# A change to a kernel

A Trainium2 kernel in Tile for eight cores. Each change is traced through the code before it is run; then its result is given, and at the end why.

## The inputs

From the reference program:

~~~python
D_MODEL = 1024
BATCH = 1
SEQ = 256
DEPTH = 2
N_MIXERS = 2
S5_GROUP = 16
S5_GROUPS = D_MODEL // S5_GROUP
S5_STATE = 64
HEAD_DIM = 64
N_HEADS = D_MODEL // HEAD_DIM
D_ATTN = N_HEADS * HEAD_DIM
DILATED_PAIRS = ((128, 1), (512, 4), (2048, 16))
N_DIL_GROUPS = len(DILATED_PAIRS)
ATTN_BLOCK = 128
N_BUCKETS = 32
MAX_DISTANCE = 2048
D_FF = ((8 * D_MODEL // 3 + 127) // 128) * 128
N_EXPERTS = 8
TOP_K = 2
D_FF_EXPERT = 7 * D_MODEL // 2
N_S5_LAYERS = (DEPTH + 1) // 2
N_ATTN_LAYERS = DEPTH // 2
DEEPNORM_ALPHA = (2 * DEPTH) ** 0.25
DEEPNORM_BETA = (8 * DEPTH) ** -0.25
LN_EPS = 1e-5
NEG_INF = -1e30
kernel_name = 'hybrid_s5_dilated_attn_moe_deepnorm'
~~~

The reference program's inputs, by name, type and shape, before any split over the cores:

~~~text
x: bfloat16 [1, 256, 1024]
s5_w_in: bfloat16 [1, 1024, 1024]
s5_a_re: bfloat16 [1, 64, 64]
s5_a_im: bfloat16 [1, 64, 64]
s5_log_dt: bfloat16 [1, 64]
s5_b_re: bfloat16 [1, 64, 64, 16]
s5_b_im: bfloat16 [1, 64, 64, 16]
s5_c_re: bfloat16 [1, 64, 16, 64]
s5_c_im: bfloat16 [1, 64, 16, 64]
s5_d: bfloat16 [1, 1024]
s5_w_glu: bfloat16 [1, 1024, 2048]
attn_w_qkv: bfloat16 [1, 1024, 9216]
attn_w_o: bfloat16 [1, 1024, 1024]
rel_bias: bfloat16 [32, 16]
ffn_w1: bfloat16 [1, 1024, 2816]
ffn_w3: bfloat16 [1, 1024, 2816]
ffn_w2: bfloat16 [1, 2816, 1024]
moe_w_router: bfloat16 [1, 1024, 8]
moe_w1: bfloat16 [1, 8, 1024, 3584]
moe_w3: bfloat16 [1, 8, 1024, 3584]
moe_w2: bfloat16 [1, 8, 3584, 1024]
ln_g: bfloat16 [2, 2, 1024]
ln_b: bfloat16 [2, 2, 1024]
~~~

## The kernel

This version passes the check below. Parts that the changes do not touch are left out, as marked.

~~~python
import math
import numpy as np
import ml_dtypes
import concourse.bass as bass
from concourse import mybir
bf = mybir.dt.bfloat16
f32 = mybir.dt.float32
i32 = mybir.dt.int32
DepSync = mybir.DependencyClass.Sync
DepReason = mybir.DependencyReason.DATA
DependencyInfo = mybir.DependencyInfo
ACT = mybir.ActivationFunctionType
ALU = mybir.AluOpType
AX = mybir.AxisListType
ALPHA = 4 ** 0.25
EPS = 1e-5
NEG = -1e30
DIL = (1, 4, 16)
def input_shard_spec():
    A = ("core_a", "core_b", "hbm")
    B = ("core_a", "core_b")
    return {
# ... lines 23 to 41 left out
def _bucket(d):
    d = np.maximum(d, 0)
    large = 16 + (np.log(np.maximum(d, 1) / 16) / math.log(2048 / 16) * 16).astype(np.int64)
    large = np.minimum(large, 31)
    return np.where(d < 16, d, large).astype(np.int32)
def _consts():
    p = np.arange(128)
    ident = np.eye(128)
# ... lines 50 to 65 left out
def _onehot():
    m = np.arange(384)
    d = 255 - m
    oh = np.zeros((33, 3, 384))
    for g, dil in enumerate(DIL):
        ok = (d >= 0) & (d % dil == 0)
        if dil == 1:
            ok &= d <= 128
        b = _bucket(np.maximum(d, 0))
        oh[b[ok], g, m[ok]] = 1
        oh[32, g, ~ok] = NEG
    return oh.reshape(33, 1152).astype(ml_dtypes.bfloat16)
def kernel(tc, ins, outs):
    nc = tc.nc
    ET = mybir.EngineType
    G = [list(range(8))]
    V, SC, GP, PE = nc.vector, nc.scalar, nc.gpsimd, nc.tensor
    R1, R3, R2, RP, END = 0, 57344, 114688, 172032, 211456
    with tc.sbuf_pool(name="arena", bufs=1) as A, tc.psum_pool(name="ps", bufs=1) as PS, \
            tc.manual_schedule(engines={ET.SP, ET.PE, ET.Activation, ET.DVE}):
        off = {}
        class Region:
            def __init__(self, lo, hi):
                self.at, self.hi = lo, hi
            def __call__(self, shape, dt, name, n=1):
                off[name] = self.at
                size = (int(np.prod(shape[1:])) * (2 if dt == bf else 4) + 31) // 32 * 32
                out = []
                for i in range(n):
                    assert self.at + size <= self.hi, (name, self.at, size, self.hi)
                    out.append(A.tile(shape, dt, name="%s%d" % (name, i), offset=self.at))
                    self.at += size
                return out if n > 1 else out[0]
        def bank(name):
            return PS.tile([128, 512], f32, name=name, tag="a", bufs=3)
        def bbank(name):
            return PS.tile([128, 1024], bf, name=name, tag="a", bufs=3)
        def wide(name):
            return PS.tile([128, 1024], f32, name=name, tag="w", bufs=2)
        def exchange(dst, src, pat, kind):
            with tc.collective(replica_groups=G, shared_outs=[dst], sems=1) as cc:
                (r,) = cc.sems
                n = cc.remote_dma_broadcast_einops(dst, src, remote_sem=r, **{kind: pat})
                cc.wait_inc(r, n, acquire=[dst])
        def ag(dst, src):
            exchange(dst, src, "R p f -> S p R f", "repeat")
        def ag_rows(dst, src):
            exchange(dst, src, "R a b d -> S (R a) b d", "repeat")
        def a2a(dst, src):
            exchange(dst, src, "R p S c -> S p R c", "rearrange")
        chain = []
        def load(out, in_, depth=4):
            i = nc.sync.dma_start(out=out, in_=in_)
            if len(chain) >= depth:
                tc.add_manual_dep(i.ins, chain[-depth].ins.name, DependencyInfo(DepSync, DepReason))
            chain.append(i)
        flat_ = lambda t: t[:].rearrange("p k t -> p (k t)")
        def stt(out, a, s, b, op0=ALU.mult, op1=ALU.add):
            V.scalar_tensor_tensor(out, a, s, b, op0, op1)
        S1, S3, S2, SP_ = Region(R1, R3), Region(R3, R2), Region(R2, RP), Region(RP, END)
        pid_s = nc.sync.partition_id()
# ... lines 127 to 133 left out
        SC.dma_start(out=a4[:, 0], in_=ins["s5_a_re"][0].rearrange("(j g) p -> (g p) j", j=4))
# ... lines 135 to 141 left out
        ident, iota = cst[:, 0:128], cst[:, 128:384]
# ... lines 143 to 173 left out
        def warm(n):
            scratch = PS.tile([128, 512], f32, name="scratch", tag="d", bufs=1)
            for _ in range(n):
                PE.matmul(scratch[:, 0:384], ident, cst[:, 0:384], start=True, stop=True)
        MAGIC = 12582912.0
        T = lambda n: S1([128, 4], f32, n)
# ... lines 180 to 183 left out
        TB = S3([128, 4, 3, 256], bf, "TB")
# ... lines 185 to 188 left out
        BT = S3([128, 8, 128], bf, "BT")
        CT = S3([128, 4, 128], bf, "CT")
        CN = S3([128, 4, 128], bf, "CN")
# ... lines 192 to 197 left out
        def table_ops(j):
            return [lambda: V.tensor_scalar(rt[j][:], iota, fr[:, j:j + 1], None, ALU.mult),
                    lambda: V.tensor_scalar(rk[j][:], rt[j][:], MAGIC, -MAGIC, ALU.add, ALU.add),
                    lambda: V.tensor_sub(rt[j][:], rt[j][:], rk[j][:])]
        def table_act(j):
            SC.activation(rk[j][:], rt[j][:], ACT.Abs)
            SC.activation(TB[:, j, 2], rt[j][:], ACT.Sin, scale=2 * math.pi)
            SC.activation(TB[:, j, 1], rk[j][:], ACT.Sin, scale=-2 * math.pi, bias=hpi[:])
            SC.activation(TB[:, j, 0], rt[j][:], ACT.Sin, scale=-2 * math.pi)
        def window(j):
            t = TB[:, j, 0]
            return bass.AP(tensor=t.tensor, offset=t.offset, ap=[list(t.ap[0]), [256, 2], [256, 2], [1, 256]])
        def xhalf(a):
            px = bbank("px")
            for k in range(8):
                PE.transpose(px[:, k * 128:(k + 1) * 128], xin[a][:, k * 128:(k + 1) * 128], ident)
            SC.copy(xT[:, :, a * 128:(a + 1) * 128], px[:].rearrange("p (k t) -> p k t", k=8))
        SC.preload_act_table_set("natural_log_exp_and_others")
        SC.activation(dt[:], l4[:], ACT.Exp)
# ... lines 217 to 227 left out
        to = [o for j in range(4) for o in table_ops(j)]
# ... lines 229 to 236 left out
        qib = qi[:].unsqueeze(2).to_broadcast([128, 4, 16])
        qo = [lambda: V.tensor_mul(s2[:], sh1[:], sh1[:]),
              lambda: V.tensor_mul(abi[:], mag[:], sn1[:]),
              lambda: V.tensor_scalar(cs[:], s2[:], -2.0, 1.0, ALU.mult, ALU.add),
              lambda: V.tensor_mul(t4[:], abi[:], lim),
              lambda: V.tensor_mul(abr[:], mag[:], cs[:]),
              lambda: V.tensor_mul(t2[:], abi[:], lre[:]),
              lambda: stt(t3[:], abr[:], -1.0, lre[:], ALU.add, ALU.mult),
              lambda: stt(t1[:], abr[:], -1.0, lim, ALU.add, ALU.mult),
              lambda: V.tensor_add(qr[:], t3[:], t4[:]),
              lambda: V.tensor_sub(qi[:], t2[:], t1[:]),
              lambda: V.tensor_mul(qr[:], qr[:], den[:]),
              lambda: V.tensor_mul(qi[:], qi[:], den[:]),
              lambda: V.tensor_mul(b1[0][:], bri[:, 0], qrb),
              lambda: V.tensor_mul(b1[1][:], bri[:, 1], qib),
              lambda: V.tensor_mul(b1[2][:], bri[:, 1], qrb),
              lambda: V.tensor_mul(b1[3][:], bri[:, 0], qib),
              lambda: V.tensor_sub(bb[:, 0], b1[0][:], b1[1][:]),
              lambda: V.tensor_add(bb[:, 1], b1[2][:], b1[3][:])]
        to[3]()
        for i in range(9):
# ... lines 258 to 261 left out
        for c in range(2):
            for eng, j0 in ((V, 0), (GP, 2)):
                eng.tensor_mul(bblk[:, c, j0:j0 + 2], bb[:, c, j0:j0 + 2].unsqueeze(2).to_broadcast([128, 2, 8, 16]),
                               mskb[:, j0:j0 + 2].unsqueeze(3).to_broadcast([128, 2, 8, 16]))
        for o in to[9:]:
            o()
        V.tensor_copy(dskf[:], dsk[:])
        V.tensor_scalar(dd[:], ident, dskf[:], None, ALU.mult)
        for c in range(2):
            GP.tensor_mul(cblk[:, c], cri[:, c].unsqueeze(1).to_broadcast([128, 8, 64]),
                          mskc.unsqueeze(2).to_broadcast([128, 8, 64]))
        pu = wide("pu")
        for k in range(8):
            PE.matmul(pu[:, 0:256], win[:, k], xT[:, k], start=(k == 0), stop=(k == 7))
        SC.copy(uT[:], pu[:, 0:256])
        table_act(1)
        pb1 = bbank("pb1")
        for i in range(8):
            PE.transpose(pb1[:, i * 128:(i + 1) * 128], bblk[:, i % 2, i // 2].rearrange("p g c -> p (g c)"), ident)
        for c in range(2):
            V.tensor_copy(BT[:, c * 4:c * 4 + 4].rearrange("p a b -> p (a b)"), pb1[:, c * 512:(c + 1) * 512])
        py = wide("py")
        bu = S3([128, 2, 256], bf, "bu", 4)
        M = S3([128, 2, 2, 256], bf, "M", 2)
        g_ = S3([128, 2, 256], bf, "g_", 4)
        P_ = S3([128, 2, 2, 256], bf, "P_", 4)
        def bu_mm(j):
            pj = bank("pj")
            PE.matmul(pj[:, 0:256], BT[:, 2 * j], uT[:], start=True, stop=True)
            PE.matmul(pj[:, 256:512], BT[:, 2 * j + 1], uT[:], start=True, stop=True)
            SC.copy(bu[j][:].rearrange("p a b -> p (a b)"), pj[:])
        pvs = {}
        def pre(j):
            V.tensor_mul(M[j % 2][:], window(j), bu[j][:].unsqueeze(1).to_broadcast([128, 2, 2, 256]))
            pvs[j] = bank("pv")
            for x_ in range(2):
                PE.matmul(pvs[j][:], ident, M[j % 2][:, :, x_], start=(x_ == 0), stop=(x_ == 1))
        def scan(j):
            mb_ = mag[:, j:j + 1].to_broadcast([128, 256])
            for o in range(2):
                V.tensor_tensor_scan(g_[j][:, o], mb_, pvs[j][:, o * 256:(o + 1) * 256], 0.0, ALU.mult, ALU.add)
        def post(j):
            (V if j >= 3 else GP).tensor_mul(P_[j][:], window(j), g_[j][:].unsqueeze(1).to_broadcast([128, 2, 2, 256]))
        def cmm(j):
            for o, w_ in ((0, CT), (1, CN)):
                for x_ in range(2):
                    PE.matmul(py[:, 0:256], w_[:, j], P_[j][:, o, x_], start=False, stop=(j == 3 and o == 1 and x_ == 1))
        bu_mm(0)
        bu_mm(1)
        pre(0)
        pt = bbank("pt_ln")
        PE.transpose(pt[:, 0:64], lnrow[:], ident[0:64, 0:64])
        lnf = SP_([128, 2, 4, 8], f32, "lnf")
        bv = S1([2, 1152], bf, "bv")
        pb = wide("pbias")
        pbs = (pb[0:2, 0:384], pb[0:2, 512:896], PS.tile([128, 512], f32, name="pbc", tag="d", bufs=1)[0:2, 0:384])
        for g in range(3):
            PE.matmul(pbs[g], rb[:], oh[:, g * 384:(g + 1) * 384], start=True, stop=True)
        table_act(2)
        SC.copy(lnf[:].rearrange("p a b c -> p (a b c)"), pt[:, 0:64])
        bu_mm(2)
        pre(1)
        scan(0)
        post(0)
        bu_mm(3)
        table_act(3)
        scan(1)
        post(1)
        pre(2)
        pre(3)
        pc1 = bbank("pc1")
        for i in range(8):
            PE.transpose(pc1[:, i * 128:(i + 1) * 128], cblk[:, i // 4, (i % 4) * 2:(i % 4) * 2 + 2].rearrange("p g c -> p (g c)"), ident)
        SC.copy(CT[:].rearrange("p b c -> p (b c)"), pc1[:, 0:512])
        SC.activation(CN[:].rearrange("p b c -> p (b c)"), pc1[:, 512:1024], ACT.Copy, scale=-1.0)
        for g in range(3):
            SC.copy(bv[:, g * 384:(g + 1) * 384], pbs[g])
        SC.preload_act_table_set("gelu_apprx_tanh_and_others")
        PE.matmul(py[:, 0:256], dd[:], uT[:], start=True, stop=False)
        scan(2)
        post(2)
        cmm(0)
        cmm(1)
        warm(6)
        scan(3)
        post(3)
        cmm(2)
        cmm(3)
        gT = S3([128, 256], bf, "gT")
        SC.activation(gT[:], py[:, 0:256], ACT.Gelu_apprx_tanh)
        XT = SP_([128, 8, 256], bf, "XT", 2)
        gA = XT[0]
        ag(gA[:], gT[:])
        SC.preload_act_table_set("silu_and_others")
        res0 = SP_([128, 8, 32], bf, "res0")
        V.tensor_copy(res0[:], xT[:, :, bass.ds(pid_v * 32, 32)])
        bscr = nc.dram_tensor("bscr", [2, 3, 384], bf)
        bm = SP_([128, 6, 256], bf, "bm")
        wglu = S3([128, 8, 256], bf, "wglu")
        load(wglu[:], ins["s5_w_glu"][0].rearrange("(k p) c -> p k c", p=128))
        wqkv = S2([128, 8, 9, 128], bf, "wqkv")
        wo = S2([128, 1024], bf, "wo")
        qz = S2([128, 3, 2, 256], bf, "qz")
        kT = S2([128, 3, 256], bf, "kT")
        vz = S2([128, 2, 3, 2, 128], bf, "vz")
        pp = S2([128, 768], bf, "pp", 2)
        pT = S2([128, 6, 128], bf, "pT", 2)
        dg = S2([128, 128], bf, "dg", 4)
        oT = S2([128, 256], bf, "oT")
        assert S2.at <= R2 + 37376
        F2 = Region(R2 + 37376, RP)
        fw1 = F2([128, 8, 352], bf, "fw1")
        fw3 = F2([128, 8, 352], bf, "fw3")
        fw2 = F2([128, 3, 1024], bf, "fw2")
        hid = F2([128, 3, 256], bf, "hid")
        fsl = F2([128, 256], bf, "fsl")
        x2c = Region(R2 + 37376, RP)([128, 8, 256], bf, "x2c")
        for k in (0, 4):
            load(fw1[:, k:k + 4], ins["ffn_w1"][0, k * 128:(k + 4) * 128].rearrange("(k p) f -> p k f", p=128))
        for k in (0, 4):
            load(fw3[:, k:k + 4], ins["ffn_w3"][0, k * 128:(k + 4) * 128].rearrange("(k p) f -> p k f", p=128))
        load(fw2[:, 0:2], ins["ffn_w2"][0, 0:256].rearrange("(k p) f -> p k f", p=128))
        load(fw2[0:96, 2], ins["ffn_w2"][0, 256:352])
        wq = ins["attn_w_qkv"][0].rearrange("(k p) (i c) -> p k i c", p=128, i=9)
        for i in range(9):
            load(wqkv[:, :, i, :], wq[:, :, i, bass.ds(pid_s * 128, 128)])
            if i == 5:
                nc.sync.dma_start(out=bscr[:].rearrange("h g m -> h (g m)"), in_=bv[:])
        load(wo[:], ins["attn_w_o"][0])
        bsrc = bscr[0, 0]
        nc.sync.dma_start(out=bm[:], in_=bass.AP(tensor=bsrc.tensor, offset=bsrc.offset, ap=[[1, 128], [384, 6], [1, 256]]))
        w2 = {}
        def load_w2s(which):
            for i in which:
                w2[i] = Region(R2 + i * 7168, RP)([128, 7, 512], bf, "w2_%d_" % i)
                load_w2(i, w2[i])
        def load_w(w_, nm):
            for e in range(2):
                for k in range(8):
                    for c in range(2):
                        load(w_[e][k][:, c * 896:(c + 1) * 896], ins[nm][0, e, k * 128:(k + 1) * 128, c * 896:(c + 1) * 896])
        def load_w2(i, w):
            h, e, q = i // 4, i // 2 % 2, i % 2
            v = ins["moe_w2"][0, e, :, h * 512:(h + 1) * 512].rearrange("(f p) d -> p f d", p=128)
            for f0, f1 in ((0, 2), (2, 4), (4, 6), (6, 7)):
                load(w[:, f0:f1], v[:, q * 7 + f0:q * 7 + f1])
        W1R = Region(R1, R3)
        w1 = [W1R([128, 1792], bf, "w1_%d_" % e, 8) for e in range(2)]
        load_w(w1, "moe_w1")
        warm(26)
        vgs = S3([128, 8, 64], bf, "vgs")
        for i in range(2):
            pg = bank("pg")
            for k in range(8):
                PE.matmul(pg[:, 0:256], wglu[:, k, i * 128:(i + 1) * 128], gA[:, k], start=(k == 0), stop=(k == 7))
            (V.tensor_copy if i else SC.copy)(vgs[:, :, i * 32:(i + 1) * 32], pg[:, 0:256].rearrange("p (s t) -> p s t", s=8))
        vgr = S3([128, 8, 64], bf, "vgr")
        sv = S3([128, 8, 32], f32, "sv")
        V.tensor_scalar(sv[:], res0[:], ALPHA, None, ALU.mult)
        a2a(vgr[:], vgs[:])
        warm(20)
        th = S3([128, 4, 64], f32, "th")
        SC.activation(th[:], vgr[:, 4:8], ACT.Tanh, scale=0.5)
# ... lines 425 to 428 left out
        zz = SP_([128, 8, 64], bf, "zz")
        ob = SP_([128, 8, 32], bf, "ob", 2)
        rs = SP_([128, 3, 32], f32, "rs")
        V.tensor_scalar(flat_(hb), vgr[:, 0:4].rearrange("p a c -> p (a c)"), 0.5, None, ALU.mult)
        stt(flat_(hb), flat_(th), 1.0, flat_(hb), ALU.add, ALU.mult)
        V.tensor_add(flat_(z), flat_(hb), flat_(sv))
        W3R = Region(R3, R2)
        w3 = [W3R([128, 1792], bf, "w3_%d_" % e, 8) for e in range(2)]
        load_w(w3, "moe_w3")
        res = SP_([128, 8, 32], f32, "res")
        def layer_norm(idx, o, wn=0):
            SC.activation(zz[:, :, 32:64], z[:], ACT.Square)
            V.tensor_copy(zz[:, :, 0:32], z[:])
            pm = bank("pm")
            for k in range(8):
                PE.matmul(pm[:, 0:64], onesm[:], zz[:, k], start=(k == 0), stop=(k == 7))
            warm(wn)
            SC.activation(rs[:, 0], pm[:, 0:32], ACT.Square)
            V.tensor_sub(zc[:], z[:], pm[:, 0:32].unsqueeze(1).to_broadcast([128, 8, 32]))
            stt(rs[:, 1], pm[:, 32:64], EPS, rs[:, 0], ALU.add, ALU.subtract)
            SC.activation(rs[:, 2], rs[:, 1], ACT.Ln, bias=epsv[:])
            SC.activation(rs[:, 2], rs[:, 2], ACT.Exp, scale=-0.5)
            V.tensor_mul(zc[:], zc[:], lnf[:, 0, idx].unsqueeze(2).to_broadcast([128, 8, 32]))
            V.tensor_mul(zc[:], zc[:], rs[:, 2].unsqueeze(1).to_broadcast([128, 8, 32]))
            V.tensor_add(o[:], zc[:], lnf[:, 1, idx].unsqueeze(2).to_broadcast([128, 8, 32]))
            if idx < 3:
                GP.tensor_add(res[:], zc[:], lnf[:, 1, idx].unsqueeze(2).to_broadcast([128, 8, 32]))
        flat = lambda t: t[:].rearrange("p k t -> p (k t)")
        layer_norm(0, ob[0], 30)
        x1T = XT[1]
        ag(x1T[:], flat(ob[0]))
        SC.preload_act_table_set("silu_and_others")
        def kslice(t, k):
            return t[:, :, k * 32:(k + 1) * 32]
        RED = SP_.at
        part = SP_([128, 8, 8, 32], bf, "part")
        got = SP_([128, 8, 256], bf, "got")
        def reduce_to_owner(mk, res, two=None):
            pks = []
            if two:
                pks = [(kp, bank("pk")) for kp in range(3)]
                for pk in pks:
                    two([pk], (0, 1))
            for kp in range(4):
# ... lines 473 to 475 left out
                elif two:
                    pk = bank("pk")
                    two([(kp, pk)], (0, 1, 2))
                else:
                    pk = bank("pk")
                    for i in range(2):
                        mk(kp * 2 + i, pk[:, i * 256:(i + 1) * 256])
                (V.tensor_copy if kp % 2 else SC.copy)(
                    part[:, :, kp * 2:kp * 2 + 2, :], pk[:].rearrange("p (k s t) -> p s k t", k=2, s=8))
            a2a(got[:], part[:].rearrange("p s k t -> p s (k t)"))
            warm(14)
            pr = bank("pr")
            for s in range(8):
                PE.matmul(pr[:, 0:256], ident, got[:, s], start=(s == 0), stop=(s == 7))
            stt(flat(z), flat(res), ALPHA, pr[:, 0:256])
        for f in range(3):
            n = 128 if f < 2 else 96
            ph = bank("ph")
            for c, w_ in enumerate((fw1, fw3)):
                for k in range(8):
                    PE.matmul(ph[0:n, c * 256:(c + 1) * 256], w_[:, k, f * 128:f * 128 + n], kslice(x1T, k), start=(k == 0), stop=(k == 7))
            SC.activation(fsl[0:n], ph[0:n, 0:256], ACT.Silu)
            V.tensor_mul(hid[0:n, f], fsl[0:n], ph[0:n, 256:512])
        SC.preload_act_table_set("natural_log_exp_and_others")
        def ffn2(pks, fs):
            for kp, pk in pks:
                for i in range(2):
                    k = kp * 2 + i
                    for f in fs:
                        n = 128 if f < 2 else 96
                        PE.matmul(pk[:, i * 256:(i + 1) * 256], fw2[0:n, f, k * 128:(k + 1) * 128], hid[0:n, f], start=(i == 0 and f == 0), stop=(i == 1 and f == 2))
        reduce_to_owner(None, res, ffn2)
        layer_norm(1, ob[1], 30)
        x2T = XT[0]
        ag(x2T[:], flat(ob[1]))
        GP.memset(qz[:], 0.0)
        GP.memset(vz[:], 0.0)
        V.tensor_copy(x2c[:].rearrange("p k (r t) -> p r k t", r=8), x2T[:].rearrange("p r (k t) -> p r k t", k=8))
        for g in range(3):
            pq = bank("pq")
            for c in range(2):
                for k in range(8):
                    PE.matmul(pq[:, c * 256:(c + 1) * 256], wqkv[:, k, g * 3 + c], kslice(x2T, k), start=(k == 0), stop=(k == 7))
            SC.activation(qz[0:64, g, 0], pq[0:64, 0:256], ACT.Copy, scale=0.125)
            SC.activation(qz[64:128, g, 1], pq[64:128, 0:256], ACT.Copy, scale=0.125)
            V.tensor_copy(kT[:, g], pq[:, 256:512])
        pp = pp + Region(R2 + 41472, R2 + 43008)([128, 384], bf, "ppb", 2)
        pT = pT + Region(R2 + 43008, RP)([128, 3, 128], bf, "pTb", 2)
        mx = SP_([128, 4], f32, "mx")
        sm = SP_([128, 4], f32, "sm")
        units = [(1, 0), (1, 1), (0, 0), (0, 1)]
        psc = {}
        for u, (qt, h) in enumerate(units):
            nk = 128 * (qt + 1)
            psc[u] = wide("psc") if qt else bank("psc")
            for g in range(3):
                o = psc[u][:, g * nk:(g + 1) * nk]
                PE.matmul(o, qz[:, g, h, qt * 128:(qt + 1) * 128], kT[:, g, 0:nk], start=True, stop=False)
                PE.matmul(o, anti, bm[:, h * 3 + g, 256 - nk:256], start=False, stop=True)
            V.tensor_reduce(mx[:, u:u + 1], psc[u][:, 0:3 * nk], AX.X, ALU.max, negate=True)
            SC.activation(pp[u][:, 0:3 * nk], psc[u][:, 0:3 * nk], ACT.Exp, bias=mx[:, u:u + 1], accum_out=sm[:, u:u + 1])
        for a in range(2):
            pvv = PS.tile([128, 512], f32, name="pvv", tag="d", bufs=1) if a == 0 else bank("pvv")
            for k in range(8):
                PE.matmul(pvv[:, 0:384], x2c[:, k, a * 128:(a + 1) * 128], wqkv[:, k, 2::3, :], start=(k == 0), stop=(k == 7))
            pv4 = pvv[:, 0:384].rearrange("p (g h c) -> p g h c", g=3, h=2)
            for u in (2 * a, 2 * a + 1):
                V.reciprocal(sm[:, u:u + 1], sm[:, u:u + 1])
                V.tensor_scalar(dg[u][:], ident, sm[:, u:u + 1], None, ALU.mult)
            V.tensor_copy(vz[:, a, :, 0, 0:64], pv4[:, :, 0])
            (V.tensor_copy if a == 0 else SC.copy)(vz[:, a, :, 1, 64:128], pv4[:, :, 1])
        po = PS.tile([128, 512], f32, name="po", tag="d", bufs=1)
        def attend(u):
            qt, h = units[u]
            ptp = wide("ptp") if qt else bank("ptp")
            for b0 in range(qt + 1):
                for b in range(3):
                    PE.matmul(ptp[:, b0 * 512 + b * 128:b0 * 512 + (b + 1) * 128], pp[u][:, (b0 * 3 + b) * 128:(b0 * 3 + b + 1) * 128], dg[u][:], start=True, stop=True)
                (V.tensor_copy if b0 else SC.copy)(pT[u][:, b0 * 3:b0 * 3 + 3].rearrange("p a b -> p (a b)"), ptp[:, b0 * 512:b0 * 512 + 384])
        def pv(u):
            qt, h = units[u]
            nb = 3 * (qt + 1)
            for b in range(nb):
                g, kt = b // (qt + 1), b % (qt + 1)
                PE.matmul(po[:, qt * 128:(qt + 1) * 128], vz[:, kt, g, h], pT[u][:, b], start=(h == 0 and b == 0), stop=(h == 1 and b == nb - 1))
        for u in range(4):
            attend(u)
        for u in range(4):
# ... lines 564 to 566 left out
        def wo_mm(k, o):
            PE.matmul(o, wo[:, k * 128:(k + 1) * 128], oT[:], start=True, stop=True)
        reduce_to_owner(wo_mm, res)
        load_w2s((0, 1, 2, 3, 4))
        x3o = ob[0]
        layer_norm(2, x3o)
        SC.preload_act_table_set("silu_and_others")
        pl = bank("pl")
        for b in range(2):
            for k in range(8):
# ... lines 577 to 583 left out
        s12 = SP_([16, 2], f32, "s12")
        SC.copy(lg[:].rearrange("p b e -> p (b e)"), pl[0:16, 0:16])
        for b in range(2):
            V.max(t8[:, b], pl[0:16, b * 8:b * 8 + 8])
# ... lines 588 to 597 left out
        V.tensor_scalar(rk8[:], rk8[:], 1.5, 0.5, ALU.is_lt, ALU.mult)
        gs = SP_([16, 2, 8], f32, "gs")
        stt(gs[:], gl[:], 1.0, rk8[:], ALU.add, ALU.mult)
        MP = Region(RED, SP_.hi)
        xg = MP([128, 2, 8, 256], bf, "xg")
        assert MP.at <= SP_.at
        gAll = SP_([128, 2, 8], f32, "gAll")
        xt3 = Region(off["XT"], off["XT"] + 4096)([16, 2, 1024], bf, "xt3")
        for b in range(2):
            px = bbank("px3")
            for k in range(8):
                PE.transpose(px[0:16, k * 128:(k + 1) * 128], x3o[:, k, b::2], ident)
            (V.tensor_copy if b else SC.copy)(xt3[:, b], px[0:16])
        x3 = SP_([128, 2, 1024], bf, "x3")
        print("SP", SP_.at, END)
        with tc.collective(replica_groups=G, shared_outs=[gAll[:], x3[:]], sems=2) as cc:
            rows = "R a b d -> S (R a) b d"
            n1 = cc.remote_dma_broadcast_einops(x3[:], xt3[:], remote_sem=cc.sems[1], repeat=rows)
            n0 = cc.remote_dma_broadcast_einops(gAll[:], gs[:], remote_sem=cc.sems[0], repeat=rows)
            cc.wait_inc(cc.sems[0], n0, acquire=[gAll[:]])
            cc.wait_inc(cc.sems[1], n1, acquire=[x3[:]])
        warm(20)
        mp = [bank("mp%d" % i) for i in range(3)]
        for i in range(3):
            V.memset(mp[i][:], 0.0)
        XR = Region(off["XT"], off["XT"] + 8192)
        act0 = XR([128, 14, 256], bf, "act0")
        act1 = Region(R1, R3)([128, 14, 256], bf, "act1")
        gt = SP_([128, 2, 2], f32, "gt")
        own2 = gAll[:, :, bass.ds((pid_v // 2) * 2, 2)]
        sel = SP_([128, 2, 2], f32, "sel")
        selb = SP_([128, 2, 2], bf, "selb")
        V.tensor_scalar(selb[:], own2, 0.0, None, ALU.is_gt)
        V.tensor_scalar(sel[:], own2, 0.0, None, ALU.is_gt)
        V.tensor_copy(gt[:], own2)
        ppos = wide("ppos")
        PE.matmul(ppos[:, 4:6], onesb[:], selb[:, 0], start=True, stop=False)
        PE.matmul(ppos[:, 4:6], onesb[:], selb[:, 1], start=False, stop=True)
        PE.matmul(ppos[:, 0:2], tri, selb[:, 0], start=True, stop=True)
        PE.matmul(ppos[:, 2:4], tri, selb[:, 1], start=True, stop=False)
        PE.matmul(ppos[:, 2:4], onesb[:], selb[:, 0], start=False, stop=True)
        cnt = SP_([1, 8], i32, "cnt")
        V.tensor_scalar(cnt[:, 0:2], ppos[0:1, 4:6], 1.0, None, ALU.max)
        pos = SP_([128, 2, 2], f32, "pos")
        V.tensor_copy(pos[:].rearrange("p a b -> p (a b)"), ppos[:, 0:4])
        S = Region(off["bm"], off["bm"] + 3072)([128, 2, 2, 256], bf, "S")
        Sg = SP_([128, 2, 2, 256], bf, "Sg")
        for e in range(2):
            for b in range(2):
                V.tensor_scalar(S[:, b, e], iota, pos[:, b, e:e + 1], sel[:, b, e:e + 1], ALU.is_equal, ALU.mult)
        def shapes(eng):
            out = []
            for i in range(2):
                n = eng.value_load(cnt[0:1, i:i + 1], min_val=1, max_val=256)
                big = (n - 1) // 128
                rows = []
                for j, shape in enumerate(([(1, n)], [(1, n), (256, 4)], [(1, big * 127 + 1)], [(1, big * 255 + 1)])):
                    r = eng.shape_register(3 + 4 * i + j)
                    eng.move_shape([r], [shape])
                    rows.append(r)
                out.append(rows)
            return out
        pn, an, vn = shapes(PE), shapes(SC), shapes(V)
        def dyn(ap, r):
            return ap.shape_from_register(r)
        for e in range(2):
            for kh in range(2):
                p_ = wide("pgx")
                for k4 in range(4):
                    k = kh * 4 + k4
                    for b in range(2):
                        PE.matmul(dyn(p_[:, k4 * 256:(k4 + 1) * 256], pn[e][0]), x3[:, b, k * 128:(k + 1) * 128], dyn(S[:, b, e], pn[e][0]), start=(b == 0), stop=(b == 1))
                dst = xg[:, e, kh * 4:kh * 4 + 4]
                src = p_[:].rearrange("p (k n) -> p k n", k=4)
                if kh:
                    V.tensor_copy(dyn(dst, vn[e][1]), dyn(src, vn[e][1]))
                else:
                    SC.activation(dyn(dst, an[e][1]), dyn(src, an[e][1]), ACT.Copy)
        for e in range(2):
            for b in range(2):
                V.tensor_scalar(Sg[:, b, e], iota, pos[:, b, e:e + 1], gt[:, b, e:e + 1], ALU.is_equal, ALU.mult)
        sl = Region(off["z"], off["z"] + 2048)([128, 256], f32, "sl", 2)
        for i in range(2):
            GP.memset(sl[i][:], 0.0)
        acts = (act0, act1)
        it = 0
        sgT = SP_([128, 2, 2, 256], bf, "sgT")
        for e in range(2):
            for f in range(14):
                p_ = mp[it % 3]
                for c, w_ in enumerate((w1, w3)):
                    for k in range(8):
                        PE.matmul(dyn(p_[:, c * 256:(c + 1) * 256], pn[e][0]), w_[e][k][:, f * 128:(f + 1) * 128], dyn(xg[:, e, k], pn[e][0]), start=(k == 0), stop=(k == 7))
                SC.activation(dyn(sl[it % 2][:], an[e][0]), dyn(p_[:, 0:256], an[e][0]), ACT.Silu)
                V.tensor_mul(acts[e][:, f], sl[it % 2][:], p_[:, 256:512])
                it += 1
                if it == 4:
                    pst = PS.tile([128, 2, 2, 2, 128], bf, name="pst", tag="w", bufs=2)
                    for b in range(2):
                        for ee in range(2):
                            for c in range(2):
                                PE.transpose(pst[:, b, ee, c], Sg[:, b, ee, c * 128:(c + 1) * 128], ident)
                if it in (6, 8):
                    b = it // 2 - 3
                    V.tensor_copy(sgT[:].rearrange("s e c (p b) -> s (e c) p b", b=2)[:, :, :, b], pst[:, b].rearrange("s e c p -> s (e c) p"))
        SC.preload_act_table_set("natural_log_exp_and_others")
        Y = Region(R1 + 7168, R1 + 28672)
        yT = Y([128, 2, 256], bf, "yT", 2)
        ys = Y([128, 2, 2, 128], bf, "ys", 2)
        partm = Y([128, 8, 4, 32], bf, "partm", 2)
        gotm = Y([128, 8, 128], bf, "gotm", 2)
        fin = Y([32, 1024], bf, "fin")
        fo = Region(R3, R3 + 28672)([32, 8, 1024], bf, "fo")
        for t in yT + ys:
            GP.memset(t[:], 0.0)
        pys = {}
        def y_mm(kb):
            h, c = kb // 4, kb % 4
            pys[kb] = bank("pyb")
            for e in range(2):
                for f in range(14):
                    PE.matmul(dyn(pys[kb][:, e * 256:(e + 1) * 256], pn[e][0]), w2[h * 4 + e * 2 + f // 7][:, f % 7, c * 128:(c + 1) * 128], dyn(acts[e][:, f], pn[e][0]), start=(f == 0), stop=(f == 13))
            y = yT[kb % 2]
            SC.activation(dyn(y[:, 0], an[0][0]), dyn(pys[kb][:, 0:256], an[0][0]), ACT.Copy)
            V.tensor_copy(dyn(y[:, 1], vn[1][0]), dyn(pys[kb][:, 256:512], vn[1][0]))
        def y_out(kb):
            h, c = kb // 4, kb % 4
            y, s_ = yT[kb % 2], ys[kb % 2]
            p_ = wide("pyt")
            pt_ = p_[:, 0:512].rearrange("p (e c d) -> p e c d", e=2, c=2)
            for e in range(2):
                PE.matmul(pt_[:, e, 0], y[:, e, 0:128], ident, start=True, stop=True)
                PE.matmul(dyn(pt_[:, e, 1], pn[e][2]), y[:, e, 128:256], dyn(ident, pn[e][2]), start=True, stop=True)
            V.tensor_copy(s_[:, :, 0], pt_[:, :, 0])
            SC.activation(dyn(s_[:, 0, 1], an[0][2]), dyn(pt_[:, 0, 1], an[0][2]), ACT.Copy)
            SC.activation(dyn(s_[:, 1, 1], an[1][2]), dyn(pt_[:, 1, 1], an[1][2]), ACT.Copy)
        def y_comb(kb):
            h, c = kb // 4, kb % 4
            s_ = ys[kb % 2]
            pc = bank("pc2")
            PE.matmul(pc[:, 0:256], s_[:, 0, 0], sgT[:, 0, 0], start=True, stop=False)
            for e in range(2):
                PE.matmul(dyn(pc[:, 0:256], pn[e][3]), s_[:, e, 1], dyn(sgT[:, e, 1], pn[e][3]), start=False, stop=False)
            PE.matmul(pc[:, 0:256], s_[:, 1, 0], sgT[:, 1, 0], start=False, stop=True)
            (SC.copy if kb % 2 else V.tensor_copy)(partm[h][:, :, c, :], pc[:, 0:256].rearrange("p (s t) -> p s t", s=8))
        pr = None
        for i in range(10):
            if i < 8:
                y_mm(i)
            if 1 <= i < 9:
                y_out(i - 1)
            if i >= 2:
                y_comb(i - 2)
            if i == 5 or i == 9:
                h = i // 9
                a2a(gotm[h][:], partm[h][:].rearrange("p s k t -> p s (k t)"))
        pr = bank("prm")
        for h in range(2):
            for s in range(8):
                PE.matmul(pr[:, h * 128:(h + 1) * 128], ident, gotm[h][:, s], start=(s == 0), stop=(s == 7))
        z2 = Y([128, 8, 32], f32, "z2")
        stt(z2[:].rearrange("p k t -> p (k t)"), flat(res), ALPHA, pr[:, 0:256])
        z, zc = z2, Y([128, 8, 32], f32, "zc2")
        layer_norm(3, ob[1])
        pf = bbank("pf")
        for k in range(8):
            PE.transpose(pf[0:32, k * 128:(k + 1) * 128], ob[1][:, k], ident)
        V.tensor_copy(fin[:, 0:512], pf[0:32, 0:512])
        SC.copy(fin[:, 512:1024], pf[0:32, 512:1024])
        ag(fo[:], fin[:])
        nc.sync.dma_start(out=outs[0][0].rearrange("(r p) d -> p r d", p=32), in_=fo[:])
~~~

## The check

Each version is built for the chip and then run in the instruction-level simulator with its race detector on. The run must end, and the outputs must be finite and agree with the reference within bounds. A version can fail by a data race, a semaphore race, a deadlock, NaN or inf, wrong values, a read of memory that it has not written, or a refusal by the build. The simulator fills memory that was never written with NaN and refuses most reads of bytes that still belong to an earlier tile. Tile gives a tile its slot at its first write; tiles of one tag take their slots in the order in which the code first writes them, while other ready work may be reordered; a deadlock over slots is found when the kernel is built.

## Change 1, to the kernel above

~~~diff
--- before.py
+++ after.py
@@ -321,14 +321,17 @@
         SC.copy(lnf[:].rearrange("p a b c -> p (a b c)"), pt[:, 0:64])
         bu_mm(2)
         pre(1)
+        warm(4)
         scan(0)
         post(0)
         bu_mm(3)
+        warm(5)
         table_act(3)
         scan(1)
         post(1)
         pre(2)
         pre(3)
+        warm(2)
         pc1 = bbank("pc1")
         for i in range(8):
             PE.transpose(pc1[:, i * 128:(i + 1) * 128], cblk[:, i // 4, (i % 4) * 2:(i % 4) * 2 + 2].rearrange("p g c -> p (g c)"), ident)
@@ -342,7 +345,6 @@
         post(2)
         cmm(0)
         cmm(1)
-        warm(6)
         scan(3)
         post(3)
         cmm(2)
@@ -358,7 +360,8 @@
         bscr = nc.dram_tensor("bscr", [2, 3, 384], bf)
         bm = SP_([128, 6, 256], bf, "bm")
         wglu = S3([128, 8, 256], bf, "wglu")
-        load(wglu[:], ins["s5_w_glu"][0].rearrange("(k p) c -> p k c", p=128))
+        for k in (0, 4):
+            load(wglu[:, k:k + 4], ins["s5_w_glu"][0, k * 128:(k + 4) * 128].rearrange("(k p) c -> p k c", p=128))
         wqkv = S2([128, 8, 9, 128], bf, "wqkv")
         wo = S2([128, 1024], bf, "wo")
         qz = S2([128, 3, 2, 256], bf, "qz")
@@ -376,15 +379,17 @@
         hid = F2([128, 3, 256], bf, "hid")
         fsl = F2([128, 256], bf, "fsl")
         x2c = Region(R2 + 37376, RP)([128, 8, 256], bf, "x2c")
-        for k in (0, 4):
-            load(fw1[:, k:k + 4], ins["ffn_w1"][0, k * 128:(k + 4) * 128].rearrange("(k p) f -> p k f", p=128))
-        for k in (0, 4):
-            load(fw3[:, k:k + 4], ins["ffn_w3"][0, k * 128:(k + 4) * 128].rearrange("(k p) f -> p k f", p=128))
-        load(fw2[:, 0:2], ins["ffn_w2"][0, 0:256].rearrange("(k p) f -> p k f", p=128))
+        for k in range(0, 8, 2):
+            load(fw1[:, k:k + 2], ins["ffn_w1"][0, k * 128:(k + 2) * 128].rearrange("(k p) f -> p k f", p=128))
+        for k in range(0, 8, 2):
+            load(fw3[:, k:k + 2], ins["ffn_w3"][0, k * 128:(k + 2) * 128].rearrange("(k p) f -> p k f", p=128))
+        for k in range(2):
+            load(fw2[:, k], ins["ffn_w2"][0, k * 128:(k + 1) * 128])
         load(fw2[0:96, 2], ins["ffn_w2"][0, 256:352])
         wq = ins["attn_w_qkv"][0].rearrange("(k p) (i c) -> p k i c", p=128, i=9)
         for i in range(9):
-            load(wqkv[:, :, i, :], wq[:, :, i, bass.ds(pid_s * 128, 128)])
+            for k in (0, 4):
+                load(wqkv[:, k:k + 4, i, :], wq[:, k:k + 4, i, bass.ds(pid_s * 128, 128)])
             if i == 5:
                 nc.sync.dma_start(out=bscr[:].rearrange("h g m -> h (g m)"), in_=bv[:])
         load(wo[:], ins["attn_w_o"][0])
@@ -547,11 +552,11 @@
         po = PS.tile([128, 512], f32, name="po", tag="d", bufs=1)
         def attend(u):
             qt, h = units[u]
-            ptp = wide("ptp") if qt else bank("ptp")
             for b0 in range(qt + 1):
+                ptp = wide("ptp") if (u, b0) in ((1, 1), (2, 0)) else bank("ptp")
                 for b in range(3):
-                    PE.matmul(ptp[:, b0 * 512 + b * 128:b0 * 512 + (b + 1) * 128], pp[u][:, (b0 * 3 + b) * 128:(b0 * 3 + b + 1) * 128], dg[u][:], start=True, stop=True)
-                (V.tensor_copy if b0 else SC.copy)(pT[u][:, b0 * 3:b0 * 3 + 3].rearrange("p a b -> p (a b)"), ptp[:, b0 * 512:b0 * 512 + 384])
+                    PE.matmul(ptp[:, b * 128:(b + 1) * 128], pp[u][:, (b0 * 3 + b) * 128:(b0 * 3 + b + 1) * 128], dg[u][:], start=True, stop=True)
+                (V.tensor_copy if b0 else SC.copy)(pT[u][:, b0 * 3:b0 * 3 + 3].rearrange("p a b -> p (a b)"), ptp[:, 0:384])
         def pv(u):
             qt, h = units[u]
             nb = 3 * (qt + 1)
@@ -607,13 +612,13 @@
             px = bbank("px3")
             for k in range(8):
                 PE.transpose(px[0:16, k * 128:(k + 1) * 128], x3o[:, k, b::2], ident)
-            (V.tensor_copy if b else SC.copy)(xt3[:, b], px[0:16])
+            SC.copy(xt3[:, b], px[0:16])
         x3 = SP_([128, 2, 1024], bf, "x3")
         print("SP", SP_.at, END)
         with tc.collective(replica_groups=G, shared_outs=[gAll[:], x3[:]], sems=2) as cc:
             rows = "R a b d -> S (R a) b d"
+            n0 = cc.remote_dma_broadcast_einops(gAll[:], gs[:], remote_sem=cc.sems[0], repeat=rows)
             n1 = cc.remote_dma_broadcast_einops(x3[:], xt3[:], remote_sem=cc.sems[1], repeat=rows)
-            n0 = cc.remote_dma_broadcast_einops(gAll[:], gs[:], remote_sem=cc.sems[0], repeat=rows)
             cc.wait_inc(cc.sems[0], n0, acquire=[gAll[:]])
             cc.wait_inc(cc.sems[1], n1, acquire=[x3[:]])
         warm(20)
@@ -645,19 +650,19 @@
         for e in range(2):
             for b in range(2):
                 V.tensor_scalar(S[:, b, e], iota, pos[:, b, e:e + 1], sel[:, b, e:e + 1], ALU.is_equal, ALU.mult)
-        def shapes(eng):
-            out = []
-            for i in range(2):
-                n = eng.value_load(cnt[0:1, i:i + 1], min_val=1, max_val=256)
-                big = (n - 1) // 128
-                rows = []
-                for j, shape in enumerate(([(1, n)], [(1, n), (256, 4)], [(1, big * 127 + 1)], [(1, big * 255 + 1)])):
-                    r = eng.shape_register(3 + 4 * i + j)
-                    eng.move_shape([r], [shape])
-                    rows.append(r)
-                out.append(rows)
-            return out
-        pn, an, vn = shapes(PE), shapes(SC), shapes(V)
+        def counts(eng):
+            return [eng.value_load(cnt[0:1, i:i + 1], min_val=1, max_val=256) for i in range(2)]
+        def shapes(eng, ns, kind, fn):
+            regs = [eng.shape_register(3 + 2 * kind + i) for i in range(2)]
+            eng.move_shape(regs, [fn(n) for n in ns])
+            return regs
+        one = lambda n: [(1, n)]
+        four = lambda n: [(1, n), (256, 4)]
+        rows_ = lambda n: [(1, (n - 1) // 128 * 127 + 1)]
+        toks_ = lambda n: [(1, (n - 1) // 128 * 255 + 1)]
+        nP, nA, nV = counts(PE), counts(SC), counts(V)
+        pn = shapes(PE, nP, 0, one)
+        an4, vn4 = shapes(SC, nA, 1, four), shapes(V, nV, 1, four)
         def dyn(ap, r):
             return ap.shape_from_register(r)
         for e in range(2):
@@ -666,16 +671,18 @@
                 for k4 in range(4):
                     k = kh * 4 + k4
                     for b in range(2):
-                        PE.matmul(dyn(p_[:, k4 * 256:(k4 + 1) * 256], pn[e][0]), x3[:, b, k * 128:(k + 1) * 128], dyn(S[:, b, e], pn[e][0]), start=(b == 0), stop=(b == 1))
+                        PE.matmul(dyn(p_[:, k4 * 256:(k4 + 1) * 256], pn[e]), x3[:, b, k * 128:(k + 1) * 128], dyn(S[:, b, e], pn[e]), start=(b == 0), stop=(b == 1))
                 dst = xg[:, e, kh * 4:kh * 4 + 4]
                 src = p_[:].rearrange("p (k n) -> p k n", k=4)
                 if kh:
-                    V.tensor_copy(dyn(dst, vn[e][1]), dyn(src, vn[e][1]))
+                    V.tensor_copy(dyn(dst, vn4[e]), dyn(src, vn4[e]))
                 else:
-                    SC.activation(dyn(dst, an[e][1]), dyn(src, an[e][1]), ACT.Copy)
+                    SC.activation(dyn(dst, an4[e]), dyn(src, an4[e]), ACT.Copy)
         for e in range(2):
             for b in range(2):
                 V.tensor_scalar(Sg[:, b, e], iota, pos[:, b, e:e + 1], gt[:, b, e:e + 1], ALU.is_equal, ALU.mult)
+        an, vn = shapes(SC, nA, 0, one), shapes(V, nV, 0, one)
+        anr = shapes(SC, nA, 2, rows_)
         sl = Region(off["z"], off["z"] + 2048)([128, 256], f32, "sl", 2)
         for i in range(2):
             GP.memset(sl[i][:], 0.0)
@@ -687,10 +694,12 @@
                 p_ = mp[it % 3]
                 for c, w_ in enumerate((w1, w3)):
                     for k in range(8):
-                        PE.matmul(dyn(p_[:, c * 256:(c + 1) * 256], pn[e][0]), w_[e][k][:, f * 128:(f + 1) * 128], dyn(xg[:, e, k], pn[e][0]), start=(k == 0), stop=(k == 7))
-                SC.activation(dyn(sl[it % 2][:], an[e][0]), dyn(p_[:, 0:256], an[e][0]), ACT.Silu)
+                        PE.matmul(dyn(p_[:, c * 256:(c + 1) * 256], pn[e]), w_[e][k][:, f * 128:(f + 1) * 128], dyn(xg[:, e, k], pn[e]), start=(k == 0), stop=(k == 7))
+                SC.activation(dyn(sl[it % 2][:], an[e]), dyn(p_[:, 0:256], an[e]), ACT.Silu)
                 V.tensor_mul(acts[e][:, f], sl[it % 2][:], p_[:, 256:512])
                 it += 1
+                if it == 2:
+                    pnr, pnt = shapes(PE, nP, 1, rows_), shapes(PE, nP, 2, toks_)
                 if it == 4:
                     pst = PS.tile([128, 2, 2, 2, 128], bf, name="pst", tag="w", bufs=2)
                     for b in range(2):
@@ -706,8 +715,6 @@
         ys = Y([128, 2, 2, 128], bf, "ys", 2)
         partm = Y([128, 8, 4, 32], bf, "partm", 2)
         gotm = Y([128, 8, 128], bf, "gotm", 2)
-        fin = Y([32, 1024], bf, "fin")
-        fo = Region(R3, R3 + 28672)([32, 8, 1024], bf, "fo")
         for t in yT + ys:
             GP.memset(t[:], 0.0)
         pys = {}
@@ -716,10 +723,10 @@
             pys[kb] = bank("pyb")
             for e in range(2):
                 for f in range(14):
-                    PE.matmul(dyn(pys[kb][:, e * 256:(e + 1) * 256], pn[e][0]), w2[h * 4 + e * 2 + f // 7][:, f % 7, c * 128:(c + 1) * 128], dyn(acts[e][:, f], pn[e][0]), start=(f == 0), stop=(f == 13))
+                    PE.matmul(dyn(pys[kb][:, e * 256:(e + 1) * 256], pn[e]), w2[h * 4 + e * 2 + f // 7][:, f % 7, c * 128:(c + 1) * 128], dyn(acts[e][:, f], pn[e]), start=(f == 0), stop=(f == 13))
             y = yT[kb % 2]
-            SC.activation(dyn(y[:, 0], an[0][0]), dyn(pys[kb][:, 0:256], an[0][0]), ACT.Copy)
-            V.tensor_copy(dyn(y[:, 1], vn[1][0]), dyn(pys[kb][:, 256:512], vn[1][0]))
+            SC.activation(dyn(y[:, 0], an[0]), dyn(pys[kb][:, 0:256], an[0]), ACT.Copy)
+            V.tensor_copy(dyn(y[:, 1], vn[1]), dyn(pys[kb][:, 256:512], vn[1]))
         def y_out(kb):
             h, c = kb // 4, kb % 4
             y, s_ = yT[kb % 2], ys[kb % 2]
@@ -727,17 +734,17 @@
             pt_ = p_[:, 0:512].rearrange("p (e c d) -> p e c d", e=2, c=2)
             for e in range(2):
                 PE.matmul(pt_[:, e, 0], y[:, e, 0:128], ident, start=True, stop=True)
-                PE.matmul(dyn(pt_[:, e, 1], pn[e][2]), y[:, e, 128:256], dyn(ident, pn[e][2]), start=True, stop=True)
+                PE.matmul(dyn(pt_[:, e, 1], pnr[e]), y[:, e, 128:256], dyn(ident, pnr[e]), start=True, stop=True)
             V.tensor_copy(s_[:, :, 0], pt_[:, :, 0])
-            SC.activation(dyn(s_[:, 0, 1], an[0][2]), dyn(pt_[:, 0, 1], an[0][2]), ACT.Copy)
-            SC.activation(dyn(s_[:, 1, 1], an[1][2]), dyn(pt_[:, 1, 1], an[1][2]), ACT.Copy)
+            SC.activation(dyn(s_[:, 0, 1], anr[0]), dyn(pt_[:, 0, 1], anr[0]), ACT.Copy)
+            SC.activation(dyn(s_[:, 1, 1], anr[1]), dyn(pt_[:, 1, 1], anr[1]), ACT.Copy)
         def y_comb(kb):
             h, c = kb // 4, kb % 4
             s_ = ys[kb % 2]
             pc = bank("pc2")
             PE.matmul(pc[:, 0:256], s_[:, 0, 0], sgT[:, 0, 0], start=True, stop=False)
             for e in range(2):
-                PE.matmul(dyn(pc[:, 0:256], pn[e][3]), s_[:, e, 1], dyn(sgT[:, e, 1], pn[e][3]), start=False, stop=False)
+                PE.matmul(dyn(pc[:, 0:256], pnt[e]), s_[:, e, 1], dyn(sgT[:, e, 1], pnt[e]), start=False, stop=False)
             PE.matmul(pc[:, 0:256], s_[:, 1, 0], sgT[:, 1, 0], start=False, stop=True)
             (SC.copy if kb % 2 else V.tensor_copy)(partm[h][:, :, c, :], pc[:, 0:256].rearrange("p (s t) -> p s t", s=8))
         pr = None
@@ -759,10 +766,17 @@
         stt(z2[:].rearrange("p k t -> p (k t)"), flat(res), ALPHA, pr[:, 0:256])
         z, zc = z2, Y([128, 8, 32], f32, "zc2")
         layer_norm(3, ob[1])
-        pf = bbank("pf")
-        for k in range(8):
-            PE.transpose(pf[0:32, k * 128:(k + 1) * 128], ob[1][:, k], ident)
-        V.tensor_copy(fin[:, 0:512], pf[0:32, 0:512])
-        SC.copy(fin[:, 512:1024], pf[0:32, 512:1024])
-        ag(fo[:], fin[:])
-        nc.sync.dma_start(out=outs[0][0].rearrange("(r p) d -> p r d", p=32), in_=fo[:])
+        fin = Y([32, 512], bf, "fin", 2)
+        fo = Region(R3, R3 + 28672)([32, 8, 512], bf, "fo", 2)
+        with tc.collective(replica_groups=G, shared_outs=[fo[0][:], fo[1][:]], sems=2) as cc:
+            ns = []
+            for h in range(2):
+                pf = bbank("pf")
+                for k in range(4):
+                    PE.transpose(pf[0:32, k * 128:(k + 1) * 128], ob[1][:, h * 4 + k], ident)
+                (V.tensor_copy if h else SC.copy)(fin[h][:], pf[0:32, 0:512])
+                ns.append(cc.remote_dma_broadcast_einops(fo[h][:], fin[h][:], remote_sem=cc.sems[h], repeat="R p f -> S p R f"))
+            for h in range(2):
+                cc.wait_inc(cc.sems[h], ns[h], acquire=[fo[h][:]])
+        for h in range(2):
+            nc.sync.dma_start(out=outs[0][0, :, h * 512:(h + 1) * 512].rearrange("(r p) d -> p r d", p=32), in_=fo[h][:])
~~~

### Trace

1. The diff, in order.
- `warm(6)` after `cmm(1)` goes. `warm(4)` enters after `pre(1)`, `warm(5)` after `bu_mm(3)`, `warm(2)` after `pre(3)`. Each makes a `scratch` tile, PSUM tag "d", `bufs=1`.
- Loads of `wglu`, `fw1`, `fw3`, `fw2`, `wqkv` are cut into smaller DMAs through `chain`.
- `attend` takes one `ptp` per `b0`, tags "a" and "w".
- Both copies into `xt3` go to ScalarE; the two broadcasts swap order.
- Shape registers become 3 + 2*kind + i, some set later.
- `fin` and `fo` become two halves, with one collective of two semaphores and two output DMAs.

2. The moved `warm` calls, facts first. `tc.manual_schedule(engines={ET.SP, ET.PE, ET.Activation, ET.DVE})` keeps PE, ScalarE and VectorE in the order of the code. `warm` writes `PS.tile([128, 512], f32, name="scratch", tag="d", bufs=1)`. Another tile of that tag stands in the same stretch: the third entry of `pbs` is `PS.tile([128, 512], f32, name="pbc", tag="d", bufs=1)[0:2, 0:384]`. Tag "d" has a single slot.

3. Who holds that slot when `warm(4)` comes up? The first write of `pbc` is `PE.matmul(pbs[g], rb[:], oh[...])` with g = 2, before `table_act(2)`. Its only reader is `SC.copy(bv[:, g * 384:(g + 1) * 384], pbs[g])` with g = 2. That loop still stands after `SC.activation(CN[:]...)`, thus after `pre(3)` and `pc1`. The diff leaves it there. The slot is released after every accessor of `pbc`, so not before that copy.

In the old code `warm(6)` followed this copy in program order: PE waited for a ScalarE copy whose own inputs were already issued ahead on PE. The new `warm(4)` precedes it.

4. Does the early `warm(4)` merely wait, or can the wait never end? The PE queue after the `pbs` matmuls reads:
- `bu_mm(2)`: 2 matmuls;
- `pre(1)`: 2 matmuls;
- `warm(4)`: 4 matmuls into `scratch`, the first needing the "d" slot;
- `bu_mm(3)`: 2 matmuls into a new `pj`;
- `warm(5)`, `pre(2)`, `pre(3)`, `warm(2)`, 8 transposes into `pc1`.

The ScalarE queue over the same stretch reads:
- `table_act(2)`, the copy to `lnf`;
- `SC.copy(bu[2]...)`;
- `SC.copy(bu[3]...)`, reading the `pj` of `bu_mm(3)`;
- `table_act(3)`;
- `SC.copy(CT...)` and the `CN` activation, reading `pc1`;
- the three `bv` copies, the third freeing `pbc`.

PE at `warm(4)` waits for the third `bv` copy. ScalarE cannot reach it before `SC.copy(bu[3]...)`, which waits for `bu_mm(3)`, queued on PE behind `warm(4)`. The `pc1` copies need PE work behind it too. The cycle is PE `warm(4)` → ScalarE `bv` copy (g = 2) → ScalarE `bu[3]` copy → PE `bu_mm(3)` → PE `warm(4)`.

5. Can something open the cycle? Could PE run `bu_mm(3)` ahead of `warm(4)`? PE is among the manually scheduled engines, and the Trainium skill's TensorE page says matmuls start and complete in program order, with only weight loads pulled ahead. Could `scratch` land in another slot? `bufs=1` leaves one. Could the slot come free before the read? The reader is an accessor of the tile, traced in the same program. No conditional stands around any of these lines, so the circular wait holds for every core and every input. Since slots are assigned when the kernel is built, it is met there.

6. The split loads. `wglu` k = 0 covers rows 0 to 511, k = 4 rows 512 to 1023: all eight k planes. `fw1` and `fw3` step 0, 2, 4, 6, two planes each. `fw2[:, k]` takes rows 0–127 and 128–255, then 256–351 into 96 partitions. `wqkv` runs 18 DMAs. Each joins `chain` with a Sync dependency on the one four back, with no cycle among DMAs. The `bscr` write stays at i == 5, before the `bm` read. Coverage is complete.

7. `attend`. For u = 0: b0 = 0 and 1 both take tag "a". For u = 1: "a", then "w". u = 2 takes "w", u = 3 "a". Columns 0 to 383 are written and read, so offset and read agree. The `psc` tiles on those tags have their last reads, the Exp activations, issued before. With `pvv` on "a" for a = 1, its copies precede `attend`. No hold across.

8. `xt3` and the swapped broadcasts. ScalarE reads PSUM bf16 and writes SBUF: legal. Each broadcast keeps its own semaphore, `cc.sems[0]` with n0 and `cc.sems[1]` with n1, so the waits match.

9. Shape registers. Kinds 0, 1, 2 with i 0, 1 give 3 to 8, no two alike on one engine. PE: `pn` 3, 4; `pnr` 5, 6; `pnt` 7, 8. ScalarE: `an4` 5, 6; `an` 3, 4; `anr` 7, 8. VectorE: `vn4` 5, 6; `vn` 3, 4. First uses: `pn` and `an4`, `vn4` in the gather, set before it; `an` at the first Silu, set before; `pnr`, `pnt` set at it == 2 and first used in `y_out` and `y_comb`. The formulas match the old ones: n = 256 gives big = 1, so 128 and 256; n = 128 gives 1 and 1.

10. The ending. In `Y`: yT 2048 + ys 2048 + partm 4096 + gotm 4096 + z2 1024 + zc2 1024 + fin 2048 = 16384 of 21504 bytes. `fo` takes 2 × 8192 = 16384 of 28672. Transposes h*4 + k cover k = 0 to 7, columns 0 to 511 of each half. The receive lies over `w3`; its expert matmuls precede two later all-to-alls, so every core has finished with those weights. Semaphores are separate per half and each output DMA reads an acquired half. Sound.

11. Weighing. Steps 6 to 10 leave nothing against the rest. Step 4 is certain on any schedule that keeps the engine orders: PE at the first added `warm` waits for a slot that only a ScalarE copy behind later PE work can free. The forecast is a deadlock over the tag "d" slot, expected when the kernel is built.

Verdict before the run: it deadlocks (chance of passing: 3 in 100).

### Result

The version deadlocked.

~~~text
concourse.bass_interp.DeadlockException: Deadlock detected!
Tile scratch_341 (needed by I-342, InstMatmult from kernel.py::177) is waiting for a slot of tag 'd' of pool 'ps' (bufs=1); all of that tag's slots are held by pbc_324.
If the tiles on a line above must be live at the same time, raise bufs= for their tag or give some of them another tag.
Core 0, ins I-343, InstMatmult from kernel.py::177 deadlocked waiting for instruction I-342, InstMatmult from kernel.py::177 to start in instruction I-343
Core 0, ins I-344, InstMatmult from kernel.py::177 deadlocked waiting for instruction I-343, InstMatmult from kernel.py::177 to start in instruction I-344
Core 0, ins I-350, InstMatmult from kernel.py::290 deadlocked waiting for instruction I-345, InstMatmult from kernel.py::177 to start in instruction I-350
Core 0, ins I-351, InstMatmult from kernel.py::291 deadlocked waiting for instruction I-350, InstMatmult from kernel.py::290 to start in instruction I-351
Core 0, ins I-352, InstTensorCopy from kernel.py::292 deadlocked waiting for instruction I-350, InstMatmult from kernel.py::290 to complete in instruction I-352
Core 0, ins I-352, InstTensorCopy from kernel.py::292 deadlocked waiting for instruction I-351, InstMatmult from kernel.py::291 to complete in instruction I-352
Core 0, ins I-354, InstMatmult from kernel.py::177 deadlocked waiting for instruction I-351, InstMatmult from kernel.py::291 to start in instruction I-354
Core 0, ins I-355, InstMatmult from kernel.py::177 deadlocked waiting for instruction I-354, InstMatmult from concourse/kernel
~~~

## Trying a fix

Step 4 found this fault: `scratch_341`, needed by I-342, is the first added `warm(4)`, and `pbc_324` holds tag `d`. A repair must queue the `bv` copies ahead of that `warm`; with `a`, `w` and `d` filling all eight banks, another slot is unavailable.

~~~diff
--- before.py
+++ after.py
@@ -320,4 +320,6 @@
         table_act(2)
         SC.copy(lnf[:].rearrange("p a b c -> p (a b c)"), pt[:, 0:64])
+        for g in range(3):
+            SC.copy(bv[:, g * 384:(g + 1) * 384], pbs[g])
         bu_mm(2)
         pre(1)
@@ -338,6 +340,4 @@
         SC.copy(CT[:].rearrange("p b c -> p (b c)"), pc1[:, 0:512])
         SC.activation(CN[:].rearrange("p b c -> p (b c)"), pc1[:, 512:1024], ACT.Copy, scale=-1.0)
-        for g in range(3):
-            SC.copy(bv[:, g * 384:(g + 1) * 384], pbs[g])
         SC.preload_act_table_set("gelu_apprx_tanh_and_others")
         PE.matmul(py[:, 0:256], dd[:], uT[:], start=True, stop=False)
~~~

The copies then need only bias matmuls already ahead on PE, so `pbc` is released before any added `warm` needs its slot. The `scratch` tiles of the other added `warm` calls wait only for earlier PE work. No tile or byte is added, and tag order stays. The remaining risk lies in parts the deadlock hid, chiefly the final collective, which now holds transposes and copies between its sends, and the shape registers set late; both read as sound. Chance of passing: 82 in 100.

The patched version passed the check.

The pass confirms that the circular wait is gone; the patched version was not run on a chip. It cures the fault and keeps every part of the change. ScalarE's `bu[2]` and later copies now queue behind three bias copies, where moving the g = 2 copy would do. Nothing makes `pbc` free before PE reaches `warm(4)`, as the try says: PE may still wait there, but that wait now ends, since the copies need no PE work behind it. "A repair must queue the `bv` copies ahead" is too strong: columns 512 to 895 of the wide `py` tile are unused and could hold the third bias result.

## Why change 1 failed

Tile frees a slot only after every access of the tile that holds it. With `bufs=1` and engines kept in code order, the holder's last reader must not need work queued behind the tile that asks next. The code gives the slot count and the orders; the release is Tile's rule. Before the change `warm(6)` stood after `cmm(1)`, behind the `bv` copies, whose inputs PE had already issued.

On a chip. The build stops while the instructions are being ordered, so no program exists and nothing reaches a chip.

The trace in hindsight. Right outcome by the right cause. Steps 3 and 4 decided it, and both hold. The sums recount: 16384 of 21504 bytes in `Y`, 16384 of 28672 for `fo`, registers 3 to 8. The patched version differs from the failing one only in where the three `bv` copies stand, so the split loads, `attend`, the swapped broadcasts, the shape registers and the halved ending passed the check along with it, though none was tested alone. Step 6's `chain` may also hold loads in left-out lines; nothing rested on that.

To carry over. When the first write of a tile is moved earlier on a manually ordered engine, find the tiles that may then hold the slots of its tag. If they hold them all, check that at least one can finish every remaining access without work queued behind the moved write.
